# A change to a kernel

A Trainium2 kernel in Tile. Each change is traced through the code before it is run; then its result is given, and at the end why.

## The inputs

From the reference program:

~~~python
D_MODEL = 1024
BATCH = 1
SEQ = 512
DEPTH = 1
SB_HEADS = 16
SB_HEAD_DIM = 64
SB_WIDTH = SB_HEADS * SB_HEAD_DIM
RET_HEADS = 4
RET_QK_DIM = 256
RET_V_DIM = 2 * RET_QK_DIM
RET_QK_WIDTH = RET_HEADS * RET_QK_DIM
RET_V_WIDTH = RET_HEADS * RET_V_DIM
N_BRANCH = 2
BLOCK = 128
D_FF = -(-8 * D_MODEL // (3 * 256)) * 256
ROPE_BASE = 10000.0
EPS = 1e-6
N_MOD = 6
IN_SPLITS = (SB_WIDTH, 2 * SB_WIDTH, 3 * SB_WIDTH,
             3 * SB_WIDTH + RET_QK_WIDTH,
             3 * SB_WIDTH + 2 * RET_QK_WIDTH,
             3 * SB_WIDTH + 2 * RET_QK_WIDTH + RET_V_WIDTH,
             3 * SB_WIDTH + 2 * RET_QK_WIDTH + 2 * RET_V_WIDTH)
IN_WIDTH = 3 * SB_WIDTH + 2 * RET_QK_WIDTH + 2 * RET_V_WIDTH + N_BRANCH * D_MODEL
CHUNK = 64
D_MIX = D_MODEL
A_HEADS = 8
A_HEAD_DIM = 64
A_WIDTH = A_HEADS * A_HEAD_DIM
IDX_HEADS = 8
IDX_DIM = 32
TOPK_MAX = 256
B_HEADS = 4
B_KEY_DIM = 64
B_VAL_DIM = 128
B_WIDTH = B_HEADS * B_VAL_DIM
B_KEY_WIDTH = B_HEADS * B_KEY_DIM
def setup_inputs(seed=0):
    out = dict(first_inputs(seed))
    for name, value in second_inputs(seed + 1).items():
        if name != "x":
            out[name + "_2"] = value
    return out
def setup_inputs(seed=0):
    import zlib
    import numpy as np
    out = dict(_drawn_inputs(seed))
    spreads = {}
    factors = {'g_norm1': 2.819,
     'b_branch': 8.0,
     'g_norm2': 2.822,
     'b_gate_2': 8.0,
     'gla_norm_2': 6.794,
     'rel_bias_2': 3.732,
     'norm_ffn_2': 3.945,
     'norm_final_2': 2.834}
    for name, (base, spread) in spreads.items():
        noise = np.random.default_rng([zlib.crc32(name.encode()), seed]).standard_normal(out[name].shape)
        drawn = base * np.exp(spread * noise) if base else spread * noise
        out[name] = jnp.asarray(drawn.astype(out[name].dtype))
    for name, factor in factors.items():
        out[name] = (out[name] * factor).astype(out[name].dtype)
    return out
~~~

## The kernel

This version passes the check below. Parts that the changes do not touch are left out, as marked.

~~~python
from collections import deque
from contextlib import ExitStack, nullcontext
import numpy as np
import concourse.bass as bass
import concourse.tile as tile
from concourse import mybir
F32 = mybir.dt.float32
F32R = mybir.dt.float32r
BF16 = mybir.dt.bfloat16
U8 = mybir.dt.uint8
AF = mybir.ActivationFunctionType
ALU = mybir.AluOpType
PSUM = bass.MemoryType.PSUM
DRAM = bass.MemoryType.DRAM
T = 512
D = 1024
KD = D // 128
FF = 2816
KF = FF // 128
# ... lines 20 to 22 left out
C_EYE, C_CHUNK, C_GLA = 3968, 4096, 4224
C_W = 4736
def constants():
    c = np.zeros((128, C_W), np.float32)
    p = np.arange(128)
    t = np.arange(T)
    inv = np.float32(10000.0) ** (-np.arange(0, 256, 2, dtype=np.float32) / np.float32(256))
    ang = inv[:, None] * t.astype(np.float32)[None, :]
    c[:, C_COS:C_COS + T] = np.cos(ang)
    c[:, C_SIN:C_SIN + T] = np.sin(ang)
    dist = t[None, :] - p[:, None]
    for h in range(4):
        lg = np.log(1.0 - 2.0 ** (-5.0 - h))
        c[:, C_DEC + h * T:C_DEC + (h + 1) * T] = np.where(dist >= 0, np.exp(np.maximum(dist, 0) * lg), 0.0) / 16.0
    c[:, C_RST:C_RST + T] = (t % 64 != 0)[None, :]
    i = np.arange(384)
    rel = np.where(i < 256, i - 128, i - 512)
    n = np.abs(rel)
    nf = np.maximum(n, 1).astype(np.float32)
    large = 8 + (np.log(nf / np.float32(8)) / np.float32(np.log(16.0)) * np.float32(8)).astype(np.int32)
    bucket = np.where(rel > 0, 16, 0) + np.where(n < 8, n, np.minimum(large, 15))
    c[0:32, C_ONEHOT:C_ONEHOT + 384] = bucket[None, :] == np.arange(32)[:, None]
    c[:, C_EYE:C_EYE + 128] = np.eye(128)
    c[:, C_CHUNK:C_CHUNK + 128] = np.where(p[None, :] // 64 <= p[:, None] // 64, 0.0, -NEG)
    blk = (p[:, None] // 64 == p[None, :] // 64) & (p[:, None] <= p[None, :])
    c[:, C_GLA:C_GLA + T] = np.tile(blk, (1, 4))
    return c
VECS = [("c", 8), ("b_ada", 48), ("g_norm1", 8), ("b_branch", 16), ("g_norm2", 8), ("g_final", 8),
        ("norm_mix_2", 8), ("gla_norm_2", 4), ("norm_ffn_2", 8), ("b_gate_2", 2)]
VOFF = {}
_o = 0
for _n, _k in VECS:
# ... lines 55 to 61 stand in the diff
G_FILL = 2.6
# ... lines 63 to 68 stand in the diff
        self.debt = 0.0
    def add(self, key, gen):
        self.q.append((key, gen))
    def step(self):
        key, gen = self.q[0]
        try:
            self.debt -= next(gen)
        except StopIteration:
            self.q.popleft()
    def fill(self, us):
        self.debt += us
        while self.debt > 0 and self.q:
            self.step()
        if not self.q:
            self.debt = 0.0
    def has(self, key):
        return any(k == key for k, _ in self.q)
    def need(self, key):
        while self.has(key):
            self.step()
        self.debt = max(self.debt, 0.0)
    def drain(self):
        while self.q:
            self.step()
        self.debt = 0.0
def run(gen):
    for _ in gen:
        pass
def build(tc, A, dump=None):
    nc = tc.nc
    with ExitStack() as es:
# ... lines 100 to 112 stand in the diff
            return x.bitcast(F32)
        def show(name, tiles):
            if dump is not None:
                dump(nc, name, tiles)
        def split(src, hi, lo):
            nc.scalar.copy(hi, src)
            nc.vector.tensor_sub(lo, src, f(hi))
        def split_new(src, tag):
            hi = new(tag, F32R)
            lo = new(tag, F32R)
            split(src, hi, lo)
            return hi, lo
        def mm3(ps, lh, ll, rh, rl, start, stop):
            nc.tensor.matmul(ps, lh, rh, start=start, stop=False)
            nc.tensor.matmul(ps, lh, rl, start=False, stop=False)
            nc.tensor.matmul(ps, ll, rh, start=False, stop=stop)
        low_engine = {"e": nc.vector}
        def weights(w, k0, kn, c0, ncol):
            raw = wtile("raw", [128, kn, ncol], F32)
            nc.sync.dma_start(raw, w[k0 * 128:(k0 + kn) * 128, c0:c0 + ncol].rearrange("(k p) n -> p k n", p=128))
            wh = wtile("wh", [128, kn, ncol], F32R)
            wl = wtile("wl", [128, kn, ncol], F32R)
            nc.scalar.copy(wh, raw)
            low_engine["e"].tensor_tensor(out=wl, in0=raw, in1=f(wh), op=ALU.subtract)
            return wh, wl
        def ksteps(kt, step):
            return [(b, min(step, kt - b)) for b in range(0, kt, step)]
        def gemm(w, kt, c0, X, evac, n0=0, k0w=0, tag="g"):
            ps = [psum(tag) for _ in range(2)]
            for b, kn in ksteps(kt, 4):
                wh, wl = weights(w, k0w + b, kn, c0, 256)
                for n, i in ((n, i) for i in range(kn) for n in range(2)) if kt == 4 else \
                        ((n, i) for n in range(2) for i in range(kn)):
                    s, k = slice(n * 128, n * 128 + 128), b + i
                    mm3(ps[n], wh[:, i, s], wl[:, i, s], X[k][0], X[k][1], b + i == 0, b + i == kt - 1)
                    if b + i == kt - 1:
                        evac(n0 + n, ps[n])
                    yield STEP
        def gemm_tok(w, c0, X, evac):
            ps = [psum("g") for _ in range(2)]
            for k0 in (0, 4):
                wh, wl = weights(w, k0, 4, c0, 256)
                for t in range(4):
                    o = ps[t // 2][:, (t % 2) * 256:(t % 2) * 256 + 256]
                    ts = slice(t * 128, t * 128 + 128)
                    for i in range(4):
                        k = k0 + i
                        xh, xl = X[k]
                        nc.tensor.matmul(o, xh[:, ts], wh[:, i], start=k == 0 and t % 2 == 0, stop=False)
                        nc.tensor.matmul(o, xh[:, ts], wl[:, i], start=False, stop=False)
                        nc.tensor.matmul(o, xl[:, ts], wh[:, i], start=False, stop=k == KD - 1 and t % 2 == 1)
                        if k == KD - 1 and t % 2 == 1:
                            for u in (t - 1, t):
                                evac(u, ps[u // 2][:, (u % 2) * 256:(u % 2) * 256 + 256])
                        yield STEP / 2
        HS = (slice(0, 256), slice(256, 512))
        def gemm_halves(w, kt, c0, ncol, X, evac, mid=None, n0=0):
            step = 1024 // ncol
            nt = ncol // 128
            ws = [weights(w, b, kn, c0, ncol) for b, kn in ksteps(kt, step)]
            for hf in range(2):
                ps = [psum("gz"[hf]) for _ in range(nt)]
                for j, (b, kn) in enumerate(ksteps(kt, step)):
                    wh, wl = ws[j]
                    for n in range(nt):
                        s = slice(n * 128, n * 128 + 128)
                        for i in range(kn):
                            k = b + i
                            mm3(ps[n][:, 0:256], wh[:, i, s], wl[:, i, s], X[k][0][:, HS[hf]], X[k][1][:, HS[hf]],
                                k == 0, k == kt - 1)
                        if k == kt - 1:
# ... lines 184 to 189 stand in the diff
            return t
        warm = small("warm", 1)
        nc.vector.memset(warm, 0.0)
        nc.scalar.activation(warm, warm, AF.Sigmoid)
        eye = const("eye", C_EYE, 128, eng=nc.scalar)
        vrows = [new("k")[:, 0:128] for _ in range(2)]
        for i, (n, k) in enumerate(VECS):
            o = VOFF[n] - (0 if i < 3 else 64)
            nc.scalar.dma_start(vrows[i > 2][o:o + k], A[n].rearrange("(k p) -> k p", p=128))
        ones = small("ones", 1)
        nc.vector.memset(ones, 1.0)
        half = small("half", 16)
        nc.vector.memset(half, -0.5)
        def rsqrt_cols(out, src, n, scale):
            t = small("ms", 16, bufs=2)
            nc.vector.tensor_scalar(t[:, :n], src, scale, EPS, op0=ALU.mult, op1=ALU.add)
            nc.gpsimd.tensor_tensor(out=out, in0=t[:, :n], in1=half[:, :n], op=ALU.pow)
        def spread(ps, col, c0=0, n=4):
            for t in range(n):
                nc.tensor.matmul(ps[:, t * 128:t * 128 + 128], col[:, c0 + t:c0 + t + 1].to_broadcast([128, 128]), eye,
                                 start=True, stop=True)
        def colsum(ps, c0, srcs, n=4):
            for t in range(n):
                for i, s in enumerate(srcs):
                    nc.tensor.matmul(ps[:, c0 + t:c0 + t + 1], s[:, t * 128:t * 128 + 128], ones[:, 0:1],
                                     start=i == 0, stop=i == len(srcs) - 1)
        w_ada4 = A["w_ada"].rearrange("(k p) (g n) -> p k g n", p=128, n=D)
        def ada_load(k, k0):
            tag = "raw" if k0 == 0 or k % 2 == 0 else "q" if k == 1 else "wl"
            n = 2 if tag == "q" else 4
            rows = []
            for j in range(k0, k0 + 4, n):
                raw = (new(tag) if n == 2 else wtile(tag, [128, 1024], F32)).rearrange("p (k n) -> p k n", n=256)
                for g in range(2):
                    nc.sync.dma_start(raw[:, :, g * 128:g * 128 + 128], w_ada4[:, j:j + n, g, k * 128:(k + 1) * 128])
                rows += [raw[:, i] for i in range(n)]
            return rows
        xr = []
        first = ada_load(0, 0)
        for t in range(4):
            xt = wtile("wh" if t < 3 else "wl", [128, D], F32)
            nc.sync.dma_start(xt, A["x"][t * 128:(t + 1) * 128])
            xr.append(xt)
        cols = small("cols", NVEC)
        def vec_cols(b):
            n = (64, NVEC - 64)[b]
            ps = psum("o")
            nc.tensor.transpose(ps[:, 0:n], vrows[b][0:n], eye[0:n, 0:n])
            nc.vector.tensor_copy(cols[:, 64 * b:64 * b + n], ps[:, 0:n])
        vec_cols(0)
        def col(n, i):
            return cols[:, VOFF[n] + i:VOFF[n] + i + 1]
        cact = small("cact", 8)
        nc.scalar.activation(cact, cols[:, 0:8], AF.Sigmoid)
        nc.vector.tensor_mul(cact, cact, cols[:, 0:8])
        bsc1 = small("bsc1", 8)
        nc.vector.tensor_scalar(bsc1, cols[:, VOFF["b_ada"] + 8:VOFF["b_ada"] + 16], 1.0, None, op0=ALU.add)
        w_in = A["w_in"]
        mod = small("mod", 48)
        def ada_part(raws, acc):
            for k in range(KD):
                w, c = raws[k], cact[:, k:k + 1]
                if k == 0:
                    nc.vector.tensor_scalar(acc, w, c, None, op0=ALU.mult)
                else:
                    nc.vector.scalar_tensor_tensor(out=acc, in0=w, scalar=c, in1=acc, op0=ALU.mult, op1=ALU.add)
        def ada_total(acc):
            ps = psum("o")
# ... lines 258 to 260 left out
        def arrive(k):
            raws = (first if k == 0 else ada_load(k, 0)) + ada_load(k, 4)
            wr = [new("q"), new("q")]
            nc.sync.dma_start(wr[0], w_in[k * 128:(k + 1) * 128, 0:512])
            last = nc.sync.dma_start(wr[1][:, 0:256], w_in[k * 128:(k + 1) * 128, 1024:1280])
# ... lines 266 to 281 left out
            junk = wtile("wl", [128, D], F32)
# ... lines 283 to 301 left out
        def ada_pair(c):
            raws = []
            for k0 in (0, 4):
                raw = wtile("raw", [128, 4, 256], F32)
# ... lines 306 to 318 left out
        def norm_mod(x, R, a, shift, out, sl=slice(0, T)):
            t = new("t")[:, sl]
            nc.vector.scalar_tensor_tensor(out=t, in0=x[:, sl], scalar=a, in1=R, op0=ALU.mult, op1=ALU.mult)
            hi, lo = out[0][:, sl], out[1][:, sl]
            if shift is None:
                split(t, hi, lo)
            else:
                nc.scalar.activation(hi, t, AF.Identity, bias=shift)
                nc.vector.scalar_tensor_tensor(out=lo, in0=t, scalar=shift, in1=f(hi), op0=ALU.add, op1=ALU.subtract)
        def pair(tag):
            return new(tag, F32R), new(tag, F32R)
# ... lines 330 to 345 left out
        ws = {}
        def w_split(k):
            wr = coming[k][1]
            wh = wtile("wh", [128, 1024], F32R)
            wl = wtile("wl", [128, 1024], F32R)
# ... lines 351 to 363 left out
        for k in range(KD):
# ... lines 365 to 370 left out
            wh, wl = ws[k]
# ... lines 372 to 381 left out
        def q_stack(ps, out, scale=1.0):
# ... lines 383 to 389 left out
        def k_stack(ps, out):
            for e in range(2):
                hr, lr = slice(64 * e, 64 * e + 64), slice(64 - 64 * e, 128 - 64 * e)
                t, lo = new("q", F32R), new("q", F32R)
# ... lines 394 to 408 left out
        def turn(blocks, rhs, out):
            for j in range(4):
                W = (4 - j) * 128
                tp = psum("r")
                for i in range(j, 4):
                    o, src = tp[:, (i - j) * 128:(i - j) * 128 + 128], blocks[i][:, j * 128:j * 128 + 128]
# ... lines 415 to 440 left out
        qs, ks, vs = [], [], {}
# ... lines 442 to 488 left out
        for h in range(17):
# ... lines 490 to 495 left out
            if h > 0:
                at = []
# ... lines 498 to 518 left out
        P2 = {}
        def rotary(d):
            hold = {}
# ... lines 522 to 536 left out
        def proj_ret(h, orr, last=None):
            for c in range(4):
                wh, wl = weights(A["w_proj_ret"], 4 * h, 4, 256 * c, 256)
# ... lines 540 to 559 left out
        for h in range(4):
# ... lines 561 to 572 left out
            def ev_g(n, ps):
                s = new("t")
                nc.scalar.activation(s, ps, AF.Sigmoid)
# ... lines 576 to 578 left out
            for c in range(2):
                run(gemm(w_in, KD, 7168 + 512 * h + 256 * c, H, ev_g, n0=2 * c))
                if c == 0:
                    ada_next()
                    for j in range(4):
                        W = (4 - j) * 128
                        js = slice(j * 128, j * 128 + 128)
                        z = psum("z")
                        for n in range(2):
                            mm3(z[:, 0:W], rk[n][0][:, js], rk[n][1][:, js], rq[n][0][:, j * 128:T], rq[n][1][:, j * 128:T],
# ... lines 589 to 591 left out
                        sh, sl = pair("q")
                        split(s[:, 0:W], sh[:, 0:W], sl[:, 0:W])
                        sc.append((sh, sl))
            of = []
            sq = None
            for e in range(4):
                o = psum("r")
                for j in range(4):
                    W = (4 - j) * 128
                    vh, vl = vv[e // 2][j // 2]
                    c0 = (j % 2) * 256 + (e % 2) * 128
                    mm3(o[:, j * 128:T], vh[:, c0:c0 + 128], vl[:, c0:c0 + 128], sc[j][0][:, 0:W], sc[j][1][:, 0:W],
                        j == 0, j == 3)
                oe = new("q")
                nc.scalar.copy(oe, o)
                of.append(oe)
                s = new("t")
                nc.scalar.activation(s, o, AF.Square)
                if sq is not None:
                    nc.gpsimd.tensor_tensor(out=s, in0=s, in1=sq, op=ALU.add)
                sq = s
            prev = []
            def ret_norm():
                yield
                st = psum("o")
                colsum(st, 0, [sq])
                rc = small("rc", 16, bufs=2)
                rsqrt_cols(rc[:, 0:4], st[:, 0:4], 4, 1.0 / 512)
                yield
                R = psum("o")
                spread(R, rc)
                for e in range(4):
                    nc.vector.tensor_mul(of[e], of[e], R)
                    nc.gpsimd.tensor_tensor(out=of[e], in0=of[e], in1=sg[e], op=ALU.mult)
                    prev.append(split_new(of[e], "q"))
            chain = ret_norm()
            if h < 3:
                rq, rk = {}, {}
                for i, _ in enumerate(gemm(w_in, KD, 3072 + 256 * (h + 1), H, rotary(rq))):
                    if i in (2, 6, 10):
                        next(chain, None)
                ada_next()
                run(gemm(w_in, KD, 4096 + 256 * (h + 1), H, rotary(rk)))
                proj_ret(h, prev)
        gret = {}
        for i, _ in enumerate(gates(10240, 8, "p", gret)):
            if i in (2, 6, 10):
                next(chain, None)
            if i % 16 == 15:
                ada_next()
        ada_finish()
        merged = {}
        def ev_merge(n, ps):
            m1 = new("q")
            nc.sync.dma_start(m1, m1spill[n])
# ... lines 647 to 656 stand in the diff
            def upd(n, ps, sl):
                if gate is None:
                    nc.vector.tensor_add(x[n][:, sl], ps, x[n][:, sl])
                else:
                    nc.vector.scalar_tensor_tensor(out=x[n][:, sl], in0=ps, scalar=mod[:, gate + n:gate + n + 1],
                                                   in1=x[n][:, sl], op0=ALU.mult, op1=ALU.add)
            def ev(n, ps):
                upd(n, ps, slice(0, T))
                for i, g in enumerate(nstat):
                    s = new("t")
                    nc.scalar.activation(s, x[n], AF.Square, scale=1.0 if g is None else col(g, n))
                    if part[i] is not None:
                        nc.gpsimd.tensor_tensor(out=s, in0=s, in1=part[i], op=ALU.add)
                    part[i] = s
            def ev_half(n, hf, ps):
                upd(n, ps, HS[hf])
                for i, g in enumerate(nstat):
                    s = new("t")[:, 0:256]
                    nc.scalar.activation(s, x[n][:, HS[hf]], AF.Square, scale=1.0 if g is None else col(g, n))
                    tails[hf][i].append(s)
            def mid(hf):
                st = psum("o")
                for i in range(len(nstat)):
                    colsum(st, 2 * i, [part[i][:, HS[hf]]] + tails[hf][i], 2)
                finish(hf, st)
            for c in range(3):
                run(gemm(w, kt, 256 * c, X, ev, n0=2 * c, tag="z" if kt == 4 and c == 1 else "g"))
            if kt <= 8:
                gemm_halves(w, kt, 768, 256, X, ev_half, mid, n0=6)
            else:
# ... lines 687 to 690 left out
                run(gemm1(w, kt, 768, X, ev6))
                gemm_halves(w, kt, 896, 128, X, ev_half, mid, n0=7)
        def gemm1(w, kt, c0, X, evac):
            ps = psum("g")
            for b, kn in ksteps(kt, 8):
                wh, wl = weights(w, b, kn, c0, 128)
                for i in range(kn):
                    mm3(ps, wh[:, i], wl[:, i], X[b + i][0], X[b + i][1], b + i == 0, b + i == kt - 1)
                yield STEP * kn
            evac(0, ps)
        def rstd(st, c0, out, oc):
            rsqrt_cols(out[:, oc:oc + 2], st[:, c0:c0 + 2], 2, 1.0 / D)
        x2 = []
        for k in range(KD):
            xk = new("p")
            nc.sync.dma_start(xk, xspill[k])
            x2.append(xk)
# ... lines 708 to 747 stand in the diff
        def fin3(hf, st):
            rc = small("rc", 16, bufs=2)
            m1 = small("rt", 2, bufs=2)
            nc.vector.tensor_scalar(m1, st[:, 0:2], 1.0 / D, EPS, op0=ALU.mult, op1=ALU.add)
            q = small("rq", 2, bufs=2)
            nc.vector.tensor_scalar(q, m1, EPS, None, op0=ALU.mult)
            nc.vector.scalar_tensor_tensor(out=q, in0=st[:, 2:4], scalar=1.0 / D, in1=q, op0=ALU.mult, op1=ALU.add)
            nc.gpsimd.tensor_tensor(out=rc[:, 2:4], in0=q, in1=half[:, 0:2], op=ALU.pow)
            nc.gpsimd.tensor_tensor(out=rc[:, 0:2], in0=m1, in1=half[:, 0:2], op=ALU.pow)
            R = psum("r")
            spread(R[:, 256:512], rc, 2, 2)
            for k in range(KD):
                norm_mod(x2[k], R[:, 256:512], gg[:, k:k + 1], None, H3[k], HS[hf])
            spread(R[:, 0:256], rc, 0, 2)
            nc.scalar.copy(R1[:, HS[hf]], R[:, 0:256])
        joint(A["w_ffn_out"], KF, hid, x2, 40, [None, "g_final"], fin3)
        show("y", x2)
        for k in range(KD):
            nc.gpsimd.dma_start(yspill[k], x2[k])
        w2 = A["w_in_2"]
        qi = [None] * 8
        def ev_qi(n, hf, ps):
            for e in range(4):
                h = 4 * n + e
                if qi[h] is None:
                    qi[h] = new("q", F32R)
                t, r = qi[h], slice(32 * e, 32 * e + 32)
                nc.scalar.copy(t[0:32, HS[hf]], ps[r])
                nc.scalar.copy(t[32:64, HS[hf]], ps[r])
                nc.vector.tensor_sub(t[64:96, HS[hf]], ps[r], f(t[0:32, HS[hf]]))
        gemm_halves(w2, KD, 1536, 256, H3, ev_qi)
        wps = psum("g")
        for k0 in (0, 4):
            raw = wtile("raw", [128, 4, 56], F32)
            nc.sync.dma_start(raw[:, :, 0:40], w2[k0 * 128:k0 * 128 + 512, 1792:1832]
                              .rearrange("(k p) n -> p k n", p=128))
            nc.sync.dma_start(raw[:, :, 40:56], w2[k0 * 128:k0 * 128 + 512, 2856:2872]
                              .rearrange("(k p) n -> p k n", p=128))
            wh = wtile("wh", [128, 4, 96], F32R)
            wl = wtile("wl", [128, 4, 96], F32R)
            nc.gpsimd.memset(f(wh), 0.0)
            nc.gpsimd.memset(f(wl), 0.0)
            split(raw[:, :, 0:40], wh[:, :, 0:40], wl[:, :, 0:40])
            split(raw[:, :, 40:56], wh[:, :, 64:80], wl[:, :, 64:80])
            for i in range(4):
                k = k0 + i
                mm3(wps[0:96], wh[:, i], wl[:, i], H3[k][0], H3[k][1], k == 0, k == 7)
        ki = new("q", F32R)
        nc.scalar.copy(ki[0:32], wps[0:32])
        nc.scalar.copy(ki[64:96], wps[0:32])
# ... lines 798 to 801 left out
        wt = psum("o")
        for i in range(3):
            nc.tensor.transpose(wt[:, i * 8:i * 8 + 8], wig[32:40, (i + 1) * 128:(i + 2) * 128], eye[32:40, 32:40])
        nc.vector.tensor_scalar(wi, wt[:, 0:24], 1.0 / 16.0, None, op0=ALU.mult)
        chunk = const("chunk", C_CHUNK, 128)
        masks = {0: chunk}
        def index_scores(i):
            W = (i + 1) * 128
            ts = slice(i * 128, W)
            scr = new("q")
            masks[i] = scr
            for h in range(8):
                z = psum("zr"[h % 2])
# ... lines 815 to 818 left out
                if h == 0:
                    nc.vector.tensor_scalar(scr[:, 0:W], d[:, 0:W], wc, None, op0=ALU.mult)
# ... lines 821 to 935 left out
        def gla_state(n, c):
# ... lines 937 to 946 left out
            for hh in range(2):
# ... lines 948 to 950 left out
                else:
                    src = st_n[(c - 1) // 4][:, ((c - 1) % 4) * 128:((c - 1) % 4) * 128 + 128]
                    nc.vector.scalar_tensor_tensor(out=dst[rr], in0=src[rr], scalar=gl["eb", n][rr, c:c + 1],
                                                   in1=kv[rr, hh * 128:hh * 128 + 128], op0=ALU.mult, op1=ALU.add)
        def gla_inner(h):
# ... lines 956 to 960 left out
            at = new("q")
# ... lines 962 to 964 left out
        def gla_out(h):
            n, rr = h // 2, slice(64 * (h % 2), 64 * (h % 2) + 64)
            at = gl["at", h]
# ... lines 968 to 982 left out
            st = psum("o")
# ... lines 984 to 988 left out
        def gla_norm(h):
            R = psum("o")
# ... lines 991 to 1050 left out
        for c in range(2):
            bg.add("va%d" % c, va_gemm(c))
            bg.add("qk%d" % c, gemm(w2, KD, 256 * c, H3, ev_qa))
            bg.add("qk%d" % c, gemm(w2, KD, 512 + 256 * c, H3, ev_ka))
        x3 = []
        def residual():
            for k in range(KD):
                xk = new("p")
                nc.sync.dma_start(xk, yspill[k])
                nc.vector.scalar_tensor_tensor(out=xk, in0=xk, scalar=col("g_final", k), in1=R1, op0=ALU.mult,
                                               op1=ALU.mult)
                x3.append(xk)
            def ev(n, ps):
                nc.vector.tensor_add(x3[n], ps, x3[n])
            late = [cat[4 + k] for k in range(4)]
            for c in range(4):
                yield from gemm(A["w_out_2"], 4, 256 * c, late, ev, n0=2 * c, k0w=4)
        bg.add("wo", residual())
        low_engine["e"] = nc.gpsimd
        gla = gla_steps()
        wait = next(gla)
        for i, us in enumerate(topk_steps()):
# ... lines 1073 to 1075 left out
            if wait is not None and not bg.has(wait):
                wait = next(gla, None)
        low_engine["e"] = nc.vector
        while wait is not None:
            bg.need(wait)
            bg.fill(G_FILL)
            wait = next(gla, None)
# ... lines 1083 to 1088 left out
        def dsa_weights(h, out, dgs):
            for i in range(4):
                W = (i + 1) * 128
                ts = slice(i * 128, W)
                mb = new("p")
                near = min(W, 256)
                nc.gpsimd.tensor_tensor(out=mb[:, W - near:W], in0=masks[i][:, W - near:W],
                                        in1=strips[h][:, 256 - near:256], op=ALU.add)
                if W > 256:
                    nc.gpsimd.tensor_scalar(mb[:, 0:W - 256], masks[i][:, 0:W - 256], far[:, h:h + 1], None, op0=ALU.add)
                z = psum("z")
                scores(z, W, ts, qa, ka, h)
                st = small("smx", 4, bufs=4)
                mn, sm, rs = (st[:, c:c + 1] for c in range(3))
                nc.vector.tensor_tensor_reduce(out=mb[:, 0:W], in0=z[:, 0:W], in1=mb[:, 0:W], op0=ALU.add, op1=ALU.min,
                                               scale=1.0, scalar=3e38, accum_out=mn)
                nc.scalar.activation(mb[:, 0:W], mb[:, 0:W], AF.Exp, bias=mn, scale=-1.0, accum_out=sm)
                nc.vector.reciprocal(rs, sm)
                nc.scalar.activation(dgs[:, ts], eye, AF.Copy, scale=rs)
                out.append(mb)
                yield
        prev = None
        for h in range(9):
            cur = None
            if h < 8:
                bg.need("qk%d" % (h // 4))
                cur = [], new("t")
                for _ in dsa_weights(h, *cur):
                    bg.fill(D_FILL[0])
            if h > 0:
                at = []
                for _ in turn(*prev, at):
                    bg.fill(D_FILL[1])
                bg.need("va%d" % ((h - 1) // 4))
                bg.fill(D_FILL[2])
                r = weigh(at, va[(h - 1) // 4], h - 1, "p")
                if r is not None:
# ... lines 1126 to 1143 stand in the diff
            nc.gpsimd.dma_start(nf[b], bass.AP(tensor=src.tensor, offset=src.offset + b * 512, ap=[[0, 128], [1, 512]]))
        y = [[None, None] for _ in range(4)]
        sfin = small("sfin", 8)
        for b in range(2):
            ps = [psum("g"), psum("g"), psum("g"), psum("o")] if b == 0 else \
                [psum("z"), psum("z"), psum("r"), psum("r")]
            for t in range(4):
                for k in range(4):
                    nc.tensor.matmul(ps[t][:, k * 128:k * 128 + 128], x3[4 * b + k][:, t * 128:t * 128 + 128], eye,
                                     start=k == 0, stop=False)
            held = []
            def products(t, k0, kn, wh, wl):
                ts = slice(t * 128, t * 128 + 128)
                for i in range(kn):
                    k = k0 + i
                    xh, xl = hid[k]
                    nc.tensor.matmul(ps[t], xh[:, ts], wh[:, i], start=False, stop=False)
                    nc.tensor.matmul(ps[t], xh[:, ts], wl[:, i], start=False, stop=False)
                    nc.tensor.matmul(ps[t], xl[:, ts], wh[:, i], start=False, stop=k == KF - 1)
            for k0, kn in ksteps(KF, 2):
                wh, wl = weights(A["w_ffn_down_2"], k0, kn, b * 512, 512)
                if k0 < KF - 6:
                    for t in range(4):
                        products(t, k0, kn, wh, wl)
                else:
                    held.append((k0, kn, wh, wl))
            for t in range(4):
# ... lines 1171 to 1175 left out
                if b == 0:
                    nc.vector.tensor_mul(y[t][0], ps[t], nf[0])
                    nc.vector.tensor_scalar(sfin[:, 2 * t:2 * t + 1], sfin[:, 2 * t:2 * t + 1], 1.0 / D, EPS, op0=ALU.mult,
                                            op1=ALU.add)
                else:
                    sm = small("fsum", 1, bufs=2)
                    nc.vector.tensor_scalar(sm, sfin[:, 2 * t + 1:2 * t + 2], 1.0 / D, sfin[:, 2 * t:2 * t + 1], op0=ALU.mult,
                                            op1=ALU.add)
                    rc = small("rfin", 1, bufs=2)
                    nc.gpsimd.tensor_tensor(out=rc, in0=sm, in1=half[:, 0:1], op=ALU.pow)
                    nc.scalar.activation(y[t][0], y[t][0], AF.Copy, scale=rc)
                    nc.vector.scalar_tensor_tensor(out=y[t][1], in0=ps[t], scalar=rc, in1=nf[1], op0=ALU.mult, op1=ALU.mult)
                    for c in range(2):
                        nc.sync.dma_start(A["out"][t * 128:(t + 1) * 128, c * 512:c * 512 + 512], y[t][c])
NAMES = ["x", "c", "w_ada", "b_ada", "g_norm1", "w_in", "b_branch", "w_proj_sb", "w_proj_ret", "w_out", "g_norm2",
         "w_ffn_in", "w_ffn_out", "g_final", "norm_mix_2", "w_in_2", "w_gate_up_2", "b_gate_2", "gla_norm_2",
         "w_out_2", "rel_bias_2", "norm_ffn_2", "w_ffn_gate_2", "w_ffn_up_2", "w_ffn_down_2", "norm_final_2"]
# ... lines 1193 to 1201 left out
def kernel(**inputs):
# ... lines 1203 to 1206 left out
    A = {n[3:]: nc.dram_tensor(n, a.shape, F32, kind="ExternalInput").ap() for n, a in arrays.items()}
    A["out"] = nc.dram_tensor("out", (T, D), F32, kind="ExternalOutput").ap()
    with tile.TileContext(nc) as tc:
        build(tc, A)
    r = run_bass_kernel_spmd(nc, [arrays], core_ids=[0])
    return r.results[0]["out"][None]
~~~

## The check

Each version is built for the chip and then run in the instruction-level simulator with its race detector on. The run must end, and the outputs must be finite and agree with the reference within bounds. A version can fail by a data race, a semaphore race, a deadlock, NaN or inf, wrong values, a read of memory that it has not written, or a refusal by the build. The simulator fills memory that was never written with NaN and refuses most reads of bytes that still belong to an earlier tile. Tile gives a tile its slot at its first write; tiles of one tag take their slots in the order in which the code first writes them, while other ready work may be reordered; a deadlock over slots is found when the kernel is built.

## Change 1, to the kernel above

~~~diff
--- before.py
+++ after.py
@@ -55,7 +55,9 @@
     VOFF[_n] = _o
     _o += _k
 NVEC = _o
-SLOTS = {"p": 32, "q": 36, "t": 12, "k": 3, "raw": 3, "wh": 3, "wl": 3}
+SLOTS = {"p": 32, "t": 12, "k": 3}
+MIX = {"q": 36, "raw": 3, "wh": 3, "wl": 3}
+FFN = {"S": 16, "raw": 5, "wh": 3, "wl": 3}
 STEP = 0.65
 SB_FILL = (1.14, 1.12, 0.46)
 T_FILL = (1.8, 2.35, 0.74)
@@ -63,6 +65,7 @@
 D_FILL = (1.2, 0.65, 0.84)
 X_EARLY = 4
 N_DIRECT = 2
+N_PLAIN = 2
 class Feed:
     def __init__(self):
         self.q = deque()
@@ -100,13 +103,23 @@
         P = es.enter_context(tc.tile_pool(name="sb", bufs=1))
         PS = es.enter_context(tc.tile_pool(name="ps", bufs=1, space=PSUM))
         DR = es.enter_context(tc.tile_pool(name="dr", bufs=1, space=DRAM))
+        region = {}
+        def lay_out(slots):
+            if region:
+                region.pop("es").close()
+            region["es"] = ExitStack()
+            region["pool"] = region["es"].enter_context(tc.tile_pool(name="rg", bufs=1, reuse_waits="tile"))
+            region["slots"] = slots
+        es.callback(lambda: region.pop("es").close())
         def new(tag, dt=F32):
-            return P.tile([128, T], dt, tag=tag, name=tag, bufs=SLOTS[tag])
+            if tag in SLOTS:
+                return P.tile([128, T], dt, tag=tag, name=tag, bufs=SLOTS[tag])
+            return region["pool"].tile([128, T], dt, tag=tag, name=tag, bufs=region["slots"][tag])
         def psum(tag):
             n = {"g": 3, "z": 2, "r": 2, "o": 1}[tag]
             return PS.tile([128, T], F32, tag=tag, name="ps_" + tag, bufs=n)
         def wtile(tag, shape, dt):
-            return P.tile(shape, dt, tag=tag, name=tag, bufs=SLOTS[tag])
+            return region["pool"].tile(shape, dt, tag=tag, name=tag, bufs=region["slots"][tag])
         def small(name, w, dt=F32, bufs=1):
             return P.tile([128, w], dt, tag=name, name=name, bufs=bufs)
         def f(x):
@@ -184,6 +197,23 @@
                             evac(n0 + n, hf, ps[n][:, 0:256])
                 if mid is not None:
                     mid(hf)
+        def gemm_quarters(w, c0, X, evac, n0=0):
+            ws = [weights(w, b, 4, c0, 256) for b in (0, 4)]
+            for hf in range(2):
+                ps = psum("gz"[hf])
+                for n in range(2):
+                    s = slice(n * 128, n * 128 + 128)
+                    for k in range(KD):
+                        wh, wl = ws[k // 4]
+                        xh, xl = X.at(k, hf)
+                        o = ps[:, n * 256:n * 256 + 256]
+                        st, sp = n == 0 and k == 0, n == 1 and k == KD - 1
+                        nc.tensor.matmul(o, wh[:, k % 4, s], xh, start=st, stop=False, skip_group_check=True)
+                        nc.tensor.matmul(o, wh[:, k % 4, s], xl, start=False, stop=False, skip_group_check=True)
+                        nc.tensor.matmul(o, wl[:, k % 4, s], xh, start=False, stop=sp, skip_group_check=True)
+                for n in range(2):
+                    evac(n0 + n, hf, ps[:, n * 256:n * 256 + 256])
+        lay_out(MIX)
         def const(name, off, w, rows=128, eng=None):
             t = new("k")[:, 0:w] if name is None else small(name, w)
             (eng or nc.gpsimd).dma_start(t[0:rows], A["consts"][0:rows, off:off + w])
@@ -647,10 +677,11 @@
             nc.vector.tensor_add(P2[n], ps, P2[n])
             nc.vector.tensor_mul(P2[n], P2[n], gret[n])
             nc.vector.tensor_add(P2[n], P2[n], m1)
-            merged[n] = split_new(P2[n], "q")
+            merged[n] = split_new(P2[n], "p")
         proj_ret(3, prev, ev_merge)
         ada_next()
         show("merged", [merged[n] for n in range(8)])
+        lay_out(FFN)
         def joint(w, kt, X, x, gate, nstat, finish):
             part = [None] * len(nstat)
             tails = [[[] for _ in nstat] for _ in range(2)]
@@ -708,40 +739,212 @@
         a2 = small("a2", 8)
         nc.vector.scalar_tensor_tensor(out=a2, in0=mod[:, 32:40], scalar=1.0,
                                        in1=cols[:, VOFF["g_norm2"]:VOFF["g_norm2"] + 8], op0=ALU.add, op1=ALU.mult)
-        H2 = [pair("p") for _ in range(KD)]
+        class Normed:
+            def __init__(self):
+                self.X = [new("p") for _ in range(KD)]
+                self.Q = {}
+                self.S = {}
+            def quarter(self, i, j):
+                if (i, j) not in self.Q:
+                    self.Q[i, j] = [wtile("S", [128, 4, 256], F32R) for _ in range(2)]
+                return self.Q[i, j]
+            def at(self, k, hf):
+                return [x[:, k % 4] for x in self.quarter(1 + hf, 1 + k // 4)]
+            def put(self, hf, a, shift, R):
+                for k in range(KD):
+                    x = self.X[k][:, HS[hf]]
+                    nc.vector.scalar_tensor_tensor(out=x, in0=a[2][k][:, HS[hf]], scalar=a[0](k), in1=R, op0=ALU.mult,
+                                                   op1=ALU.mult)
+                    hi, lo = self.at(k, hf)
+                    if shift is None:
+                        split(x, hi, lo)
+                    else:
+                        nc.scalar.activation(hi, x, AF.Identity, bias=shift(k))
+                        nc.vector.scalar_tensor_tensor(out=lo, in0=x, scalar=shift(k), in1=f(hi), op0=ALU.add,
+                                                       op1=ALU.subtract)
+                        nc.scalar.activation(x, x, AF.Identity, bias=shift(k))
+            def sums(self):
+                def of(i, j, k):
+                    return self.X[4 * (j - 1) + k][:, HS[i - 1]]
+                t = {n: [new("t") for _ in range(2)] for n in (6, 7)}
+                tt = {n: [x.rearrange("p (k n) -> p k n", n=256) for x in t[n]] for n in t}
+                for k in range(4):
+                    a, b, c, d = of(1, 1, k), of(1, 2, k), of(2, 1, k), of(2, 2, k)
+                    s2, s3 = tt[6][k // 2][:, k % 2], tt[7][k // 2][:, k % 2]
+                    nc.vector.tensor_sub(s3, a, c)
+                    nc.vector.tensor_add(c, c, d)
+                    nc.vector.tensor_sub(s2, c, a)
+                    nc.vector.tensor_sub(a, b, s2)
+                    yield
+                for n in (6, 7, 5, 3):
+                    self.S[n] = [wtile("S", [128, 4, 256], F32R) for _ in range(2)]
+                    hi, lo = self.S[n]
+                    if n in t:
+                        for h in range(2):
+                            split(tt[n][h], hi[:, 2 * h:2 * h + 2], lo[:, 2 * h:2 * h + 2])
+                    else:
+                        for k in range(4):
+                            split(of(2 if n == 5 else 1, 1, k), hi[:, k], lo[:, k])
+                    yield
+                self.S[1], self.S[2], self.S[4] = self.Q[1, 1], self.Q[1, 2], self.Q[2, 2]
+                del self.Q[2, 1]
+        class Block:
+            def __init__(self, rows, cols, X, out, tok=False):
+                self.rows, self.cols, self.X, self.out, self.tok = rows, cols, X, out, tok
+                self.kn = len(rows[0])
+                self.raw, self.w, self.ps, self.sb = {}, {}, {}, {}
+                self.done = set()
+            def load(self, i, j):
+                t = wtile("raw", [128, self.kn, 256], F32)
+                w, c = self.cols[j - 1]
+                ks, a = self.rows[i - 1], 0
+                while a < len(ks):
+                    b = a + 1
+                    while b < len(ks) and ks[b] == ks[b - 1] + 1:
+                        b += 1
+                    nc.sync.dma_start(t[:, a:b], w[ks[a] * 128:(ks[a] + b - a) * 128, c:c + 256]
+                                      .rearrange("(k p) n -> p k n", p=128))
+                    a = b
+                self.raw[i, j] = t
+            def sub(self, out, a, b):
+                nc.gpsimd.tensor_tensor(out=out, in0=a, in1=b, op=ALU.subtract)
+            def prep(self, i):
+                raw = self.raw
+                if i == 1:
+                    self.load(1, 1)
+                    src = raw[1, 1]
+                elif i == 2:
+                    self.load(2, 1)
+                    src = raw[2, 1]
+                elif i == 6:
+                    self.load(1, 2)
+                    self.load(2, 2)
+                    t1, t3, t4 = raw[1, 1], raw[1, 2], raw[2, 1]
+                    self.sub(t1, raw[1, 2], raw[1, 1])
+                    t2 = wtile("S", [128, self.kn, 256], F32)
+                    self.sub(t2, raw[2, 2], t1)
+                    self.sub(t3, raw[2, 2], raw[1, 2])
+                    self.sub(t4, raw[2, 1], t2)
+                    self.T = {6: t2, 7: t3, 5: t1, 3: raw[2, 2], 4: t4}
+                    src = t2
+                else:
+                    src = self.T[i]
+                wh = wtile("wh", [128, self.kn, 256], F32R)
+                wl = wtile("wl", [128, self.kn, 256], F32R)
+                split(src, wh, wl)
+                self.w[i] = wh, wl
+            BANK = {1: "A", 6: "A", 5: "A", 3: "A", 2: "B", 7: "C", 4: "C"}
+            TAG = {"A": "g", "B": "z", "C": "r"}
+            def product(self, i):
+                b = self.BANK[i]
+                first, last = i in (1, 2, 7), i in (3, 2, 4)
+                if first:
+                    self.ps[b] = psum(self.TAG[b])
+                ps = self.ps[b]
+                wh, wl = self.w.pop(i)
+                sh, sl = self.X.S[i]
+                for n in range(2):
+                    o = ps[:, n * 256:n * 256 + 256]
+                    s = slice(n * 128, n * 128 + 128)
+                    for k in range(self.kn):
+                        st = first and n == 0 and k == 0
+                        sp = last and n == 1 and k == self.kn - 1
+                        if self.tok:
+                            nc.tensor.matmul(o, sh[:, k, s], wh[:, k], start=st, stop=False, skip_group_check=True)
+                            nc.tensor.matmul(o, sh[:, k, s], wl[:, k], start=False, stop=False, skip_group_check=True)
+                            nc.tensor.matmul(o, sl[:, k, s], wh[:, k], start=False, stop=sp, skip_group_check=True)
+                        else:
+                            nc.tensor.matmul(o, wh[:, k, s], sh[:, k], start=st, stop=False, skip_group_check=True)
+                            nc.tensor.matmul(o, wh[:, k, s], sl[:, k], start=False, stop=False, skip_group_check=True)
+                            nc.tensor.matmul(o, wl[:, k, s], sh[:, k], start=False, stop=sp, skip_group_check=True)
+                self.done.add(i)
+                self.after(i)
+            def after(self, i):
+                if i in (1, 6, 5):
+                    self.sb[i] = new("t")
+                    nc.scalar.copy(self.sb[i], self.ps["A"])
+                if i == 2:
+                    nc.vector.tensor_add(self.sb[1], self.ps["B"], self.sb[1])
+                    self.out(1, 1, self.sb[1])
+                if i in (5, 7) and {5, 7} <= self.done:
+                    nc.vector.tensor_add(self.sb[5], self.ps["C"], self.sb[5])
+                    self.out(2, 2, self.sb[5])
+                if i == 3:
+                    self.out(1, 2, self.ps["A"])
+                if i == 4:
+                    nc.vector.tensor_add(self.sb[6], self.ps["C"], self.sb[6])
+                    self.out(2, 1, self.sb[6])
+        def play(steps):
+            for b, i in steps[:2]:
+                b.prep(i)
+            for n, (b, i) in enumerate(steps):
+                if n + 2 < len(steps):
+                    c, j = steps[n + 2]
+                    c.prep(j)
+                b.product(i)
+                yield b, i
+        def woven(blocks):
+            steps = []
+            for n, b in enumerate(blocks):
+                if n == 0:
+                    steps += [(b, 1), (b, 2)]
+                steps += [(b, 6), (b, 7), (b, 5)]
+                if n + 1 < len(blocks):
+                    c = blocks[n + 1]
+                    steps += [(c, 1), (b, 3), (b, 4), (c, 2)]
+                else:
+                    steps += [(b, 3), (b, 4)]
+            return steps
+        X2 = Normed()
         def fin2(hf, st):
             rc = small("rc", 16, bufs=2)
             rstd(st, 0, rc, 0)
             R = psum("r")
             spread(R, rc, 0, 2)
-            for k in range(KD):
-                norm_mod(x2[k], R[:, 0:256], a2[:, k:k + 1], mod[:, 24 + k:25 + k], H2[k], HS[hf])
+            X2.put(hf, (lambda k: a2[:, k:k + 1], None, x2), lambda k: mod[:, 24 + k:25 + k], R[:, 0:256])
         joint(A["w_out"], KD, merged, x2, 16, [None], fin2)
         show("x2", x2)
-        def ffn_hidden(w_a, ca, w_u, cu, X):
-            hid = []
-            for c in range(11):
-                act = {}
-                def ev_a(n, ps, sl=slice(0, T)):
-                    s = new("t")
-                    if n not in act:
-                        act[n] = new("t")
-                    nc.scalar.activation(s[:, sl], ps, AF.Sigmoid)
-                    nc.vector.tensor_mul(act[n][:, sl], ps, s[:, sl])
-                def ev_u(n, ps):
-                    nc.vector.tensor_mul(act[n], ps, act[n])
-                    i = len(hid)
-                    hid.append(split_new(act[n], "p" if i < 4 else "q"))
-                if c == 0:
-                    gemm_halves(w_a, KD, ca, 256, X, lambda n, hf, ps: ev_a(n, ps, HS[hf]))
-                else:
-                    run(gemm(w_a, KD, ca + 256 * c, X, ev_a))
-                run(gemm(w_u, KD, cu + 256 * c, X, ev_u))
-            return hid
-        hid = ffn_hidden(A["w_ffn_in"], 0, A["w_ffn_in"], FF, H2)
+        def ffn_hidden(wa, ca, wu, cu, X):
+            hid = [new("p") for _ in range(2 * N_PLAIN)]
+            sums = X.sums()
+            act = {}
+            def ev_a(n, hf, ps):
+                s = new("t")[:, 0:256]
+                if n not in act:
+                    act[n] = new("t")
+                nc.scalar.activation(s, ps, AF.Sigmoid)
+                nc.vector.tensor_mul(act[n][:, HS[hf]], ps, s)
+            def ev_u(n, hf, ps):
+                nc.vector.tensor_mul(hid[n][:, HS[hf]], ps, act[n][:, HS[hf]])
+            for c in range(N_PLAIN):
+                gemm_quarters(wa, ca + 256 * c, X, ev_a, n0=2 * c)
+                gemm_quarters(wu, cu + 256 * c, X, ev_u, n0=2 * c)
+                for _ in range(4):
+                    next(sums, None)
+            run(sums)
+            blocks = []
+            for s in range(N_PLAIN, 11):
+                hold = {}
+                hid += [new("p") for _ in range(2)]
+                def out(i, j, c, s=s, hold=hold):
+                    if j == 1:
+                        g = new("t")
+                        nc.scalar.activation(g, c, AF.Sigmoid)
+                        (nc.vector if i == 1 else nc.gpsimd).tensor_tensor(out=c, in0=c, in1=g, op=ALU.mult)
+                    hold[i, j] = c
+                    if (i, 1) in hold and (i, 2) in hold:
+                        for e in range(2):
+                            es = slice(e * 256, e * 256 + 256)
+                            nc.vector.tensor_mul(hid[2 * s + e][:, HS[i - 1]], hold[i, 2][:, es], hold[i, 1][:, es])
+                blocks.append(Block((range(0, 4), range(4, 8)), ((wa, ca + 256 * s), (wu, cu + 256 * s)), X, out))
+            for _ in play(woven(blocks)):
+                pass
+            lay_out(MIX)
+            return [split_new(h, "q" if 2 <= i < 20 else "p") for i, h in enumerate(hid)]
         gg = small("gg", 8)
         nc.vector.tensor_mul(gg, cols[:, VOFF["g_final"]:VOFF["g_final"] + 8],
                              cols[:, VOFF["norm_mix_2"]:VOFF["norm_mix_2"] + 8])
+        hid = ffn_hidden(A["w_ffn_in"], 0, A["w_ffn_in"], FF, X2)
         H3 = [pair("p") for _ in range(KD)]
         yspill = DR.tile([KD, 128, T], F32, name="yspill")
         R1 = new("k")
@@ -1126,18 +1329,18 @@
                     cat[(h - 1) // 2] = r
             prev = cur
         bg.drain()
+        lay_out(FFN)
         show("cat", [cat[n] for n in range(8)])
-        H4 = [pair("p") for _ in range(KD)]
+        X4 = Normed()
         def fin4(hf, st):
             rc = small("rc", 16, bufs=2)
             rstd(st, 0, rc, 0)
             R = psum("r")
             spread(R, rc, 0, 2)
-            for k in range(KD):
-                norm_mod(x3[k], R[:, 0:256], col("norm_ffn_2", k), None, H4[k], HS[hf])
+            X4.put(hf, (lambda k: col("norm_ffn_2", k), None, x3), None, R[:, 0:256])
         joint(A["w_out_2"], 4, cat, x3, None, [None], fin4)
         show("x4", x3)
-        hid = ffn_hidden(A["w_ffn_gate_2"], 0, A["w_ffn_up_2"], 0, H4)
+        hid = ffn_hidden(A["w_ffn_gate_2"], 0, A["w_ffn_up_2"], 0, X4)
         nf = [new("k"), new("k")]
         src = A["norm_final_2"]
         for b in range(2):
~~~

### Trace

1. The hunks, in order.
- SLOTS loses q/raw/wh/wl. MIX and FFN are two layouts of a second pool, with a new tag S (16 slots) and raw 5 in FFN.
- `N_PLAIN = 2` is added.
- `lay_out` closes and reopens a pool "rg". `new` and `wtile` route to it.
- `gemm_quarters` puts two 256-column halves in one bank (tags g, z).
- `merged` moves from q to p, then `lay_out(FFN)`.
- H2 becomes `Normed` (X in p, Q and S in tag S). `Block`, `play` and `woven` form a seven-product 2x2 multiplication on banks g, z, r.
- `ffn_hidden` writes `hid` in p, returns to MIX and splits.
- `gg` moves earlier. H4 becomes X4, after another `lay_out(FFN)`.

2. Space, in bytes per partition. A 512-wide fp32 tile is 2048 and a [128,4,256] tile is 4096. Before: 83*2048 + 9*4096 = 169984 + 36864 = 206848, plus smalls. After: P holds 47*2048 = 96256. MIX is 36*2048 + 9*4096 = 110592. FFN is 16*4096 + 11*4096 = 110592. The sum is again 206848 and no small was added, so the total of the passing version is unchanged.

3. Does any tile of a closed region get read later? At the first `lay_out(FFN)`, `merged` is p and x2 comes from `new("p")`. At the one before fin4, cat[0..3] come from `weigh(..., "p")`, x3 is p, and `bg.drain()` has consumed the rest. Inside `ffn_hidden`, Q and S are last read by `play`, before `lay_out(MIX)`, and the returned splits read only `hid` in p. Overlapping old and new tiles are ordered by the pool; the printed lines do not show `reuse_waits="tile"` being implemented, so the builder's part stays unseen.

4. Tag p through the first joint. gret is 8, P2 and H are in left-out lines. If both are p, H 16 + P2 8 + gret 8 = 32, and H is last read by the gates. In ev_merge each n adds 2 and ends gret[n] and P2[n]. Then merged 16 + x2 8 + X2.X 8 = 32 when fin2(0) writes X, while merged is still needed for the second half. That is exactly 32 of 32, so it fits.

5. Tag S. `put` creates four quarters times two = 8. `sums` adds S[6], S[7], S[5], S[3], two each: 16 of 16, during c = 1. The next S tile is t2 in `prep(6)`. Q[2,1] was last read by `gemm_quarters` of c = 1, so two slots come back. Each later t2 needs the earlier t2's split and the t4 subtraction, both traced earlier. No cycle.

6. Tags raw, wh, wl in `play`. Step order is b1 b2 b6 b7 b5 c1 b3 b4 c2 c6. `prep(6)` brings raw to 4. When c1 loads, T3 and T1 have been split, leaving raw22, T4 and c's first: 3 of 5. At c6 there are four again. Preparation runs two steps ahead: before product 1, w[1], w[2], w[6] occupy 3; prep 7 follows product 1, which releases a pair. The last block ends with 3, 4 and no successor. Closed.

7. Tag t: sums holds four, the plain pair two act plus temporaries; a block holds sb1, sb6, sb5, the next sb1 and g. All below 12.

8. Algebra. With a, b token half 1 and c, d token half 2, sums gives s3 = a-c, c' = c+d, s2 = c'-a, a' = b-s2. Overwriting is safe: a is read by s3 and s2 before `tensor_sub(a, b, s2)`, and the plain matmuls read Q, not X. Weights: t1 = w12-w11, t2 = w22-t1, t3 = w22-w12, t4 = w21-t2. Raw11 and raw21 were already split by prep 1 and 2. Bank A accumulates P1, +P6, +P5, +P3, giving C12. C11 = P1+P2. C22 = (P1+P6+P5)+P7. C21 = (P1+P6)+P7+d*t4, where t4 carries the negative sign. Expanding C12: a(w12) + b(w22), as required.

9. Gate wiring: j = 1 is the gate column, j = 2 the up column. (1,1) leaves after product 2, (2,2) after 5, (1,2) after 3, (2,1) after 4. For block c, product 2 comes before c6, so hold[1,1] exists. `hid[2*s+e][:, HS[i-1]]` matches bank columns e*256. Vector reads one PSUM operand at most; gpsimd touches sb tiles and raw only, in SBUF.

10. PSUM flags. `st` is set once per bank, on n = 0, k = 0. By the PSUM page of the Trainium skill that clears the bits of the whole 2 KiB bank on the written quadrants, so the n = 1 half overwrites first and later products add. No second start hits a bank with a group open: c's product 1 takes another g bank (2 of 3), B has one product, and c7 comes after b4. Mid-group copies `nc.scalar.copy(self.sb[i], self.ps["A"])` share a bank with the next product; the same page says that the hardware allows a synchronised read mid-group, every matmul of `product` here has `skip_group_check=True`, and Tile orders same-bank accesses of two engines.

11. Final splits: is p short? x2 8 + hid 22 = 30. i = 0 takes two: 32, then hid[0] ends: 31. i = 1's hi takes the 32nd, and its lo must wait while hid[1] is still live. Does that lock? Later p writes queue behind it, but i = 2 writes q, 18*2 = 36 slots all new in MIX. That split depends on nothing of i = 1, so it may be scheduled ahead; hid[2] ends and gives lo its slot. i = 20, 21 come with plenty free. After that, 8 + 8 + H3's 16 = 32. It relies on reordering across tags, which Tile does for ready work.

12. `put`: hi = x+shift rounded, lo = (x+shift)-hi, then x is shifted in place for `sums`; with shift None it splits. Later readers take x after that write through Tile's tracking. `gg` is only written earlier. S[1], S[2], S[4] are assigned by `run(sums)` before any product.

13. Weighing. No printed line gives a certain fault. The riskiest access is lo of hid[1], a 33rd p tile; it closes through `"q" if 2 <= i < 20`, which lets hid[2] be freed independently. Remaining doubts are the region handover, that lo slot, and extra rounding of the seven-product form before a top-k choice. Forecast: the version passes.

Verdict before the run: it passes the check (chance of passing: 73 in 100).

### Result

The version passed the check. It also gave the right result on a Trainium2 chip.

## Why change 1 passed

A near version deadlocked:

~~~text
DeadlockException: Deadlock detected!
Tile q_10896 (needed by I-10898, InstTensorCopy from kernel.py::131) is waiting for a slot of tag 'q' (without tag= or offset=, a tile's tag is its name) of pool 'rg' (bufs=36); all of that tag's slots are held by q_10824, q_10825, q_10828, q_10829, q_10832, q_10833, q_10836, q_10837, q_10840, q_10841, q_10844, q_10845, q_10848, q_10849, q_10852, q_10853, q_10856, q_10857, q_10860, q_10861, q_10864, q_10865, q_10868, q_10869, q_10872, q_10873, q_10876, q_10877, q_10880, q_10881, q_10884, q_10885, q_10888, q_10889, q_10892, q_10893.
[cut]
~~~

From that version to this one:

~~~diff
--- before.py
+++ after.py
@@ -941,5 +941,5 @@
                 pass
             lay_out(MIX)
-            return [split_new(h, "p" if i < 2 else "q") for i, h in enumerate(hid)]
+            return [split_new(h, "q" if 2 <= i < 20 else "p") for i, h in enumerate(hid)]
         gg = small("gg", 8)
         nc.vector.tensor_mul(gg, cols[:, VOFF["g_final"]:VOFF["g_final"] + 8],
~~~

The tightest place is the return of `ffn_hidden`. Its 22 split pairs are 44 tiles, and all stay live through `joint(A["w_ffn_out"], KF, hid, ...)`, because every column group reads every `X[k]`, up to the last `gemm_halves`. MIX gives q 36 slots, so 18 pairs fit.

The near version sent `i` from 2 to 21, 20 pairs or 40 tiles, to q. Its message lists 36 held tiles, q_10824 to q_10893, which are 18 pairs. The waiting q_10896 is likely the hi half for `i` = 20, written by `nc.scalar.copy(hi, src)`. No held pair can be released before the projection that needs the missing ones.

`"q" if 2 <= i < 20 else "p"` puts exactly 36 in q and the other 8 in p. Tag p can take them: `x2` 8 and `hid` 22 make 30 at the start; later `x2` 8, the 8 split tiles and the 16 of `H3` make 32 of 32. In between, the lo tile for `i` = 1 waits until the `i` = 2 split into q frees `hid[2]`. The rule, that a waiting tile needs a holder able to end without it, comes from the code's slot counts and the message.

The trace in hindsight. Step 11 decided it: it counted 18 pairs as 36 in q and reached 32 in p with `H3`.

Step 5 is false in "Each later t2 needs the earlier t2's split and the t4 subtraction": 14 of the 16 S slots stay held and two are free, so the second block's t2 takes the other one and only the third waits for the first. Step 9 is too narrow in "gpsimd touches sb tiles and raw only": `self.sub` also writes and reads t2 of tag S, and the gate product reads `g` of tag t; all of these are in SBUF, so its conclusion stands.

Steps 3 and 4 rested partly on code that is not printed: how `reuse_waits="tile"` acts, and the tags of `H` and `P2`. The pass settles the region handover and the lo slot for the check, and the numerical doubt of step 13 within its bounds; the chip also gave the right result.

To carry over. When results that all stay live until one consumer are spread over slot tags, count the live tiles per tag at that consumer, and also during the conversion, where old and new tiles coexist.
